# A change to a kernel

A Trainium2 kernel in Tile for eight cores. Each change is traced through the code before it is run; then its result is given, and at the end why.

## The inputs

From the reference program:

~~~python
D_MODEL = 1024
BATCH = 1
SEQ = 1024
DEPTH = 2
DEC_BATCH = 1
DEC_SEQ = 512
PAST_LEN = 128
N_META = 16
HEAD_DIM = 64
BLOCK = 128
WINDOW = 128
ROPE_THETA = 10000.0
EPS = 1e-6
NEG_INF = -1e30
A_WIDTH = D_MODEL // 2
A_HEADS = A_WIDTH // HEAD_DIM
A_KV_HEADS = A_HEADS // 4
A_GROUP = A_HEADS // A_KV_HEADS
B_WIDTH = D_MODEL - A_WIDTH
B_VDIM = 2 * HEAD_DIM
B_HEADS = B_WIDTH // B_VDIM
MIX_WIDTH = A_WIDTH + B_WIDTH
A_Q = A_HEADS * HEAD_DIM
A_KV = A_KV_HEADS * HEAD_DIM
B_QK = 2 * B_HEADS * HEAD_DIM
IN_SIZES = (A_Q, A_KV, A_KV, A_WIDTH, B_QK, B_QK, B_WIDTH, B_WIDTH)
IN_WIDTH = A_Q + 2 * A_KV + A_WIDTH + 2 * B_QK + 2 * B_WIDTH
kernel_name = 'hymba_style_window_gqa_diff_attn_encoder'
_drawn_inputs = setup_float32
def setup_float32(seed: int = 0) -> dict:
    key = jax.random.key(0)
    ks = jax.random.split(key, 14)
    f32 = jnp.float32
    return {
        'x_prompt': jax.random.normal(ks[0], (BATCH, SEQ, D_MODEL), f32),
        'x_sample': jax.random.normal(ks[1], (DEC_BATCH, DEC_SEQ, D_MODEL), f32),
        'meta_tokens': jax.random.normal(ks[2], (N_META, D_MODEL), f32),
        'w_in': jax.random.normal(ks[3], (DEPTH, D_MODEL, IN_WIDTH), f32) * D_MODEL ** -0.5,
        'w_out': jax.random.normal(ks[4], (DEPTH, MIX_WIDTH, D_MODEL), f32) * MIX_WIDTH ** -0.5,
        'pre_norm_g': 1.0 + 0.02 * jax.random.normal(ks[5], (DEPTH, D_MODEL), f32),
        'post_norm_g': 1.0 + 0.02 * jax.random.normal(ks[6], (DEPTH, D_MODEL), f32),
        'sink_logits': 0.5 * jax.random.normal(ks[7], (DEPTH, A_HEADS), f32),
        'lambda_q1': 0.1 * jax.random.normal(ks[8], (DEPTH, HEAD_DIM), f32),
        'lambda_k1': 0.1 * jax.random.normal(ks[9], (DEPTH, HEAD_DIM), f32),
        'lambda_q2': 0.1 * jax.random.normal(ks[10], (DEPTH, HEAD_DIM), f32),
        'lambda_k2': 0.1 * jax.random.normal(ks[11], (DEPTH, HEAD_DIM), f32),
        'subln_g': 1.0 + 0.02 * jax.random.normal(ks[12], (DEPTH, B_VDIM), f32),
    }
def setup_float32(seed=0):
    import zlib
    import numpy as np
    out = dict(_drawn_inputs(seed))
    spreads = {}
    factors = {}
    for name, (base, spread) in spreads.items():
        noise = np.random.default_rng([zlib.crc32(name.encode()), seed]).standard_normal(out[name].shape)
        drawn = base * np.exp(spread * noise) if base else spread * noise
        out[name] = __import__('jax').numpy.asarray(drawn.astype(out[name].dtype))
    for name, factor in factors.items():
        out[name] = (out[name] * factor).astype(out[name].dtype)
    return out
def setup_inputs():
    return {k: jnp.asarray(v).astype(jnp.bfloat16) for k, v in setup_float32(0).items()}
~~~

## The kernel

This version passes the check below. Parts that the changes do not touch are left out, as marked.

~~~python
import math
from contextlib import ExitStack
import numpy as np
import ml_dtypes
import concourse.bass as bass
from concourse import mybir
from concourse.libnrt import PhysicalAddress, get_dma_mask_from_physical, logical_to_physical_core_id
F32 = mybir.dt.float32
BF = mybir.dt.bfloat16
ALU = mybir.AluOpType
ACTF = mybir.ActivationFunctionType
AX = mybir.AxisListType
# ... lines 13 to 15 left out
T = 196
# ... lines 17 to 24 left out
def _tables():
    inv = 1.0 / (10000.0 ** (np.arange(0, 64, 2, dtype=np.float32) / 64))
    out = np.zeros((8, 128, 2, T), np.float32)
# ... lines 28 to 62 left out
def emit(tc, ins, outs, tabs, safe, flag):
    tab_d, cst_d, mm_d = tabs
    nc = tc.nc
    V, A, P, G = nc.vector, nc.scalar, nc.tensor, nc.gpsimd
# ... lines 67 to 69 left out
    def after(d, trig):
        tc.add_manual_dep(
            d.ins, trig.ins.name,
            mybir.DependencyInfo(mybir.DependencyClass.Sync, mybir.DependencyReason.DATA),
            reason="dma order")
    with tc.sbuf_pool(name="const", bufs=1) as cp, \
# ... lines 76 to 86 left out
        with tc.manual_schedule():
            ends = {}
            def open_gather():
                ends["P"] = wp.tile([128, 8, 1024], BF, name="ea", tag="w_aq")
                ends["S"] = wp.tile([64, 8, 1024], BF, name="eb", tag="w_ag") if safe else wp.tile([128, 4, 1024], BF, name="eb", tag="w_bk")
                shared = [ends["P"][:], ends["S"][:]] + ([] if safe else [oka[:]])
                return stack.enter_context(tc.collective(replica_groups=GROUPS, shared_outs=shared, sems=4))
            def gather(cc, i, src, dst, whole, out):
# ... lines 95 to 99 left out
                for arm in tc.SwitchCoreId([mybir.EngineType.Pool, mybir.EngineType.SP], n=512):
# ... lines 101 to 106 left out
                    cc.remote_dma(dst(rank), src, remote_sem=cc.sems[i], pid=pa.pnc, routing_id=arm.pa.rid, dma_engine_mask=masks_[rank])
# ... lines 108 to 157 left out
            tab = cp.tile([128, 2, T], F32, name="tab")
# ... lines 159 to 169 left out
            W = {}
            def load_w(l, nm):
                off, n = w_specs[nm]
                if nm in ("aq", "ag"):
                    W[nm[1], l] = wp.tile([128, 8, 1024], BF, name=f"w_{nm}{l}", tag=f"w_{nm}")
                if nm[1] in "qg":
                    lo = 512 * (nm[0] == "b")
                    t = W[nm[1], l][:, :, lo:lo + 512]
                else:
                    t = wp.tile([128, 8, n], BF, name=f"w_{nm}{l}", tag=f"w_{nm}")
                src = w_in[l].rearrange("(k p) c -> p k c", p=128)
                W[nm, l] = t
                return [nc.sync.dma_start(out=t[:, :, :], in_=src[:, :, off:off + n])]
# ... lines 183 to 187 left out
            for nm in ("kv", "bk", "aq", "bv", "bq"):
                load_w(0, nm)
# ... lines 190 to 194 left out
            for i, nm in enumerate(("lambda_q1", "lambda_k1", "lambda_q2", "lambda_k2")):
                nc.gpsimd.dma_start(out=lamv[:, i, :], in_=ins[nm].rearrange("l d -> (l d)").partition_broadcast(128))
# ... lines 197 to 235 left out
            PAs = {s: ap.tile([128, FS[s] // 16 if s == "P" else 4, 3, 128], BF, name=f"PA{s}") for s in "PS"}
# ... lines 237 to 239 left out
            def newT(d, nm, s, l, bufs=2):
                d[s] = dp.tile([128, 8, FS[s]], BF, name=f"{nm}{s}{l}", tag=f"{nm}{s}", bufs=bufs)
                return d[s]
            for s, x, n in (("S", xb, 68), ("P", xa, 128)):
                F = FS[s]
                newT(xT, "xT", s, 0), newT(hT, "hT", s, 0), newT(sq, "sq", s, 0, 1)
                pt = acc(f"ptx{s}", BF)
                ptv = pt[:, 0:8 * F].rearrange("p (c t) -> p c t", t=F)
# ... lines 248 to 250 left out
                A.activation(sq[s][:], ptv, ACTF.Square)
                V.tensor_tensor(hT[s][:], ptv, g_b, ALU.mult)
                V.tensor_copy(xT[s][:], ptv)
            def rsqrt(out, in_, n, nparts=128, tmp=None):
                t = out if tmp is None else tmp
                A.activation(t, in_, ACTF.Ln, bias=epst[0:nparts, 0:1], scale=1.0 / n)
                A.activation(out, t, ACTF.Exp, scale=-0.5)
# ... lines 258 to 261 left out
            def small_vectors():
                vectors(16, 34)
                for l in range(2):
                    V.tensor_scalar(sublns[:, l:l + 1], vec[:, 32 + l:33 + l], 1.0 - lam_init[l], None, ALU.mult)
                lprod = cp.tile([128, 2, 2, 64], F32, name="lprod")
                V.tensor_tensor(lprod[:].rearrange("p a l d -> p a (l d)"), lamv[:, 0::2, :], lamv[:, 1::2, :], ALU.mult)
                lsum = cp.tile([128, 2, 2], F32, name="lsum")
                V.tensor_reduce(lsum[:].rearrange("p a l -> p (a l)"), lprod[:].rearrange("p a l d -> p (a l) d"), AX.X, ALU.add)
                A.activation(lsum[:], lsum[:], ACTF.Exp)
                V.tensor_tensor(nlam[:], lsum[:, 1, :], lsum[:, 0, :], ALU.subtract)
                for l in range(2):
                    V.tensor_scalar(nlam[:, l:l + 1], nlam[:, l:l + 1], -lam_init[l], None, ALU.add)
            for l in range(2):
# ... lines 275 to 299 left out
                def rope(src, n, outf, s, name):
                    F = FS[s]
                    raw = dp.tile([128, 4, F], BF, name=name + "raw", tag="raw" + s)
                    A.activation(raw[:, 0:n, :], src, ACTF.Copy)
# ... lines 304 to 314 left out
                if True:
                    nsem = [0]
                    def a2a(dst, src, pat="R p S f -> S p R f"):
                        sem = cc.sems[nsem[0]]
                        nsem[0] += 1
                        inc = cc.remote_dma_broadcast_einops(dst, src, remote_sem=sem, rearrange=pat)
                        cc.wait_inc(sem, inc, acquire=[dst])
                        return cc.last_trigger
                    done = {}
# ... lines 324 to 338 left out
                    def stage_bk(s):
                        t = proj(big(f"pbk{s}{l}")[:, 0, :], W["bk", l], 4, s)
                        def out_bk(t1, t2):
                            V.tensor_tensor(sndk[s][64:128, 0::2, :], t1[0:64], t2[0:64], ALU.add)
                            done["k", s] = V.tensor_tensor(sndk[s][64:128, 1::2, :], t1[64:128], t2[64:128], ALU.add)
                            a2a(K[s][:], sndk[s][:])
                        return rope(t, 4, out_bk, s, f"bk{s}{l}")
                    def stage_q(s, h):
                        nm = "aq" if h == 0 else "bq"
                        t = proj(big(f"pq{h}{s}{l}")[:, 0, :], W[nm, l], 4, s)
                        def out_q(t1, t2):
                            for e in range(2):
                                r = slice(64 * e, 64 * e + 64)
                                done["q" + str(h), s] = V.tensor_tensor(sndq[s][64 * h:64 * h + 64, e::2, :], t1[r], t2[r], ALU.add)
# ... lines 353 to 355 left out
                    def stage_v(s):
# ... lines 357 to 365 left out
                        def fin():
                            if s == "S":
                                V.tensor_tensor(sbv[:, 0::2, :], tv, rstd[s].unsqueeze(1).to_broadcast([128, 4, F]), ALU.mult)
                                done["v", s] = V.tensor_copy(sbv[:, 1::2, :], sbv[:, 0::2, :])
# ... lines 370 to 373 left out
                            A.activation(sv[:, :, :, 129:193], avt, ACTF.Copy, scale=rtk[s])
                            bvt = t[:, 0, :].rearrange("p (a d) -> p a d", d=128)
                            A.activation(sndv[:, 0::2, 0:128], bvt, ACTF.Copy, scale=rtk[s])
                            done["v", s] = V.tensor_copy(sndv[:, 1::2, 0:128], sndv[:, 0::2, 0:128])
# ... lines 378 to 380 left out
                    def stage_gate(s, h):
                        F = FS[s]
                        if h == 0:
                            gate[s] = dp.tile([128, 8, F], BF, name=f"gate{s}{l}", tag=f"gate{s}", bufs=1)
                        t = proj(big(f"pg{h}{s}{l}")[:, 0, :], W["ag" if h == 0 else "bg", l], 4, s)
                        F = FS[s]
                        def fin(split=False):
                            z = dp.tile([128, 4, F], BF, name=f"z{s}{l}{h}", tag="z" + s)
                            e = dp.tile([128, 4, F], F32, name=f"e{s}{l}{h}", tag="e" + s, bufs=1)
                            V.tensor_tensor(z[:], t, rstd[s].unsqueeze(1).to_broadcast([128, 4, F]), ALU.mult)
                            V.tensor_scalar(e[:], z[:], -40.0, None, ALU.max)
                            A.activation(e[:], e[:], ACTF.Exp, scale=-1.0)
                            A.activation(e[:], e[:], ACTF.Ln, bias=epst[:, 1:2])
                            sg = dp.tile([128, 4, F], BF, name=f"sg{s}{l}{h}", tag="sg" + s)
                            def fin1():
                                A.activation(sg[:], e[:], ACTF.Exp, scale=-1.0)
                                return fin2
                            def fin2():
                                V.tensor_tensor(gate[s][:, 4 * h:4 * h + 4, :], sg[:], z[:], ALU.mult)
                            return fin1 if split else fin1()
                        return fin
# ... lines 402 to 404 left out
                    def unpack(dst, src, n):
                        V.tensor_copy(dst[:, 0:512].rearrange("p (r t) -> p r t", t=64), src[0:n, :, 0:64])
                        V.tensor_copy(dst[:, 512:640].rearrange("p (r t) -> p r t", t=16), src[0:n, :, 52:68])
# ... lines 408 to 411 left out
                    def operands_S():
                        for j0, n in ((0, 4), (4, 1)):
                            pt = acc(f"pvt{l}{j0}", BF)
                            ptv = pt[:].rearrange("p (c t) -> p c t", t=256)
# ... lines 416 to 419 left out
                            if j0 == 0:
                                A.activation(VBs[:, 0:4, 0:128], ptv[:, :, 0:128], ACTF.Copy)
# ... lines 422 to 443 left out
                    def put(s, half, dst0, dst1, src, rl, n):
# ... lines 445 to 452 left out
                        done["o" + half, s] = m
                    def send_o(s, half):
                        dst = (ra if half == "A" else rb)[s]
                        return a2a(dst[0:128 if s == "P" else 64], so[half, s][:])
# ... lines 457 to 474 left out
                    def maxima(h, s):
# ... lines 476 to 481 left out
                        pt = misc(f"pmx{h}{s}{l}", BF)
                        ptv = pt[:].rearrange("p (c t) -> p c t", t=128)
# ... lines 484 to 493 left out
                        if h == "A":
                            esq[s] = dp.tile([128, 8], F32, name=f"esq{s}{l}", tag="esq")
                            A.activation(esq[s][:, 0:nb], mb[:, 0:nb], ACTF.Exp, scale=-SC, bias=sinkf[:, l:l + 1])
# ... lines 497 to 499 left out
                    def steps_A(s):
                        nb = NB[s]
                        ro = 0 if s == "P" else 8
                        so["A", s] = dp.tile([128 if s == "P" else 64, 8, 64], BF, name=f"soA{s}{l}", tag=f"soA{s}", bufs=1)
# ... lines 504 to 515 left out
                        def scores(j0):
# ... lines 517 to 528 left out
                            A.activation(PA[:, j0:j0 + 2].rearrange("p j d t -> p j (d t)"), t[:, :, 0:384], ACTF.Exp, scale=SC)
# ... lines 530 to 533 left out
                        def scores_m():
# ... lines 535 to 542 left out
                            A.activation(PAm[:], t[:, 0:ng, :].rearrange("p a t -> p (a t)"), ACTF.Exp, scale=SC)
# ... lines 544 to 557 left out
                    def steps_B(s):
                        nb = NB[s]
                        ro = 12 if s == "P" else 20
                        so["B", s] = dp.tile([128 if s == "P" else 64, 8, 128], BF, name=f"soB{s}{l}", tag=f"sndq{s}" if s == "P" else "soBS", bufs=1)
                        ntile = (nb + 2) // 3
                        accs, first, pbs = {}, {}, {}
                        def scores(j):
                            if safe and j == 0:
                                maxima("B", s)
                            t = big(f"sb{l}{s}{j}")
                            for h in range(nb // 4):
                                if safe and j == nb:
                                    meta_scores(t[:, h, :], "B", s, 4 * h)
                                else:
                                    P.matmul(t[:, h, :], ksrc(s, j), qsrc("B", s, 4 * h, 4 * h + 4), start=True, stop=True)
                                for i in range(4):
                                    submax(t[:, h, 128 * i:128 * i + 128], "B", s, 4 * h + i)
                            pb = dp.tile([128, 1024], BF, name=f"pb{l}{s}{j}", tag="pb", bufs=3)
                            A.activation(pb[:, 0:nb * 128], t[:, 0:nb // 4, :].rearrange("p a t -> p (a t)"), ACTF.Exp, scale=SC)
                            pbs[j] = pb
                        def outputs(j):
                            for b in range(nb):
                                g, i = divmod(b, 3)
                                if j == 0 and i == 0:
                                    accs[g] = acc(f"ob{l}{s}{g}")
                                m = P.matmul(accs[g][:, 129 * i:129 * i + 129], pbs[j][:, 128 * b:128 * b + 128], vsrc("B", s, j),
                                             start=(j == 0 and i == 0), stop=(j == nb), skip_group_check=True)
                                if j == nb and (i == 2 or b == nb - 1):
                                    n = i + 1
                                    v = accs[g][:, 0:129 * n].rearrange("p (b c) -> p b c", c=129)
                                    rl = rls[:, ro + 3 * g:ro + 3 * g + n]
                                    V.reciprocal(rl, v[:, :, 128])
                                    put(s, "B", 3 * g, 3 * g + n, v[:, :, 0:128], rl, n)
                            if j == nb:
                                send_o(s, "B")
                        return [(lambda j=j: scores(j), lambda j=j: outputs(j)) for j in range(nb + 1)]
                    def pipeline(steps, extra={}):
                        for i in range(len(steps) + 2):
                            if i < len(steps):
                                steps[i][0]()
                            if i in extra:
                                extra[i]()
                            if i >= 2:
                                steps[i - 2][1]()
                    def step_metas():
                        groups = []
                        esm = es if not safe else dp.tile([16, 4], F32, name="esm", tag="esm")
                        def safe_scores():
# ... lines 606 to 609 left out
                            for p in range(2):
                                ms = misc(f"ms{p}")
                                col = gi = 0
                                for h, w in (("B", 129), ("A", 65)):
                                    for s in "PS":
# ... lines 615 to 617 left out
                                        for j in (range(NB[s] + 1) if h == "B" else (0, NB[s])):
# ... lines 619 to 627 left out
                                            tl.append((j, col))
                                            col += 16
                                        gi += 1
                                        if p == 1:
                                            groups.append((h, w, s, tl))
                                if p == 0:
                                    pt = acc("pmxm", BF)
                                    ptv = pt[:].rearrange("p (c t) -> p c t", t=128)
# ... lines 636 to 642 left out
                                    A.activation(esm[:], mbm[:], ACTF.Exp, scale=-SC, bias=sinkf[0:16, l:l + 1])
                            A.activation(PQ[:, 0:288], ms[:, 0:288], ACTF.Exp, scale=SC)
                        def scores():
# ... lines 646 to 649 left out
                            for h, w in (("B", 129), ("A", 65)):
                                for s in "PS":
# ... lines 652 to 654 left out
                                    for j in (range(NB[s] + 1) if h == "B" else (0, NB[s])):
                                        P.matmul(ms[:, col:col + 16], ksrc(s, j), qm, start=True, stop=True)
                                        tl.append((j, col))
                                        col += 16
                                    groups.append((h, w, s, tl))
                            A.activation(PQ[:, 0:288], ms[:, 0:288], ACTF.Exp, scale=SC)
# ... lines 661 to 688 left out
                    def owner_diff(s):
                        n = FS[s] if (l == 0 or s == "P") else 64
                        b = rb[s]
                        dd = dp.tile([128, 4, 128], F32, name=f"dd{l}{s}", tag="dd", bufs=1)
                        V.scalar_tensor_tensor(dd[0:n], b[0:n, 1::2, :], nlam[0:n, l:l + 1], b[0:n, 0::2, :], ALU.mult, ALU.add)
                        dsq = dp.tile([128, 4, 128], F32, name=f"dsq{l}{s}", tag="dsq", bufs=1)
                        A.activation(dsq[0:n], dd[0:n], ACTF.Square)
                        dss = dp.tile([128, 4], F32, name=f"dss{l}{s}", tag="dss")
                        dn = dp.tile([128, 4, 128], BF, name=f"dn{l}{s}", tag="dn")
                        ow[s] = dn
                        def fin():
                            V.tensor_reduce(dss[0:n], dsq[0:n], AX.X, ALU.add)
                            rsqrt(dss[0:n], dss[0:n], 128, n)
                            return lambda: V.tensor_tensor(dn[0:n], dd[0:n], dss[0:n].unsqueeze(2).to_broadcast([n, 4, 128]), ALU.mult)
                        return fin
                    def owner_TA(s):
                        n = 128
                        og[s] = dp.tile([128, 8, FS[s]], BF, name=f"og{s}{l}", tag=f"og{s}", bufs=1)
                        pt = misc(f"pta{s}{l}", BF)
                        ptv = pt[:].rearrange("p (c t) -> p c t", t=128)
                        a2 = ra[s][0:n].rearrange("p r d -> p (r d)")
                        for c in range(4):
                            P.transpose(ptv[:, c, 0:n], a2[:, 128 * c:128 * c + 128], ident[0:n, 0:n])
                        return lambda: V.tensor_tensor(og[s][:, 0:4, 0:n], ptv[:, 0:4, 0:n], gate[s][:, 0:4, 0:n], ALU.mult)
                    def owner_TB(s):
                        n = 128
                        pt = misc(f"ptb{s}{l}", BF)
                        ptv = pt[:].rearrange("p (c t) -> p c t", t=128)
                        for c in range(4):
                            P.transpose(ptv[:, c, 0:n], ow[s][0:n, c, :], ident[0:n, 0:n])
                        return lambda: V.scalar_tensor_tensor(og[s][:, 4:8, 0:n], ptv[:, 0:4, 0:n], sublns[:, l:l + 1], gate[s][:, 4:8, 0:n], ALU.mult, ALU.mult)
                    def owner_T(s):
                        n = FS[s] if (l == 0 or s == "P") else 64
                        og[s] = dp.tile([128, 8, FS[s]], BF, name=f"og{s}{l}", tag=f"og{s}", bufs=1)
                        pt = misc(f"pt{s}{l}", BF)
                        ptv = pt[:].rearrange("p (c t) -> p c t", t=128)
                        a2 = ra[s][0:n].rearrange("p r d -> p (r d)")
                        for c in range(4):
                            P.transpose(ptv[:, c, 0:n], a2[:, 128 * c:128 * c + 128], ident[0:n, 0:n])
                        for c in range(4):
                            P.transpose(ptv[:, 4 + c, 0:n], ow[s][0:n, c, :], ident[0:n, 0:n])
                        def fin():
                            V.tensor_tensor(og[s][:, 0:4, 0:n], ptv[:, 0:4, 0:n], gate[s][:, 0:4, 0:n], ALU.mult)
                            V.scalar_tensor_tensor(og[s][:, 4:8, 0:n], ptv[:, 4:8, 0:n], sublns[:, l:l + 1], gate[s][:, 4:8, 0:n], ALU.mult, ALU.mult)
                        return fin
                    class Out:
                        def __init__(self, s, l=l):
                            self.s, self.l, self.F = s, l, FS[s] if l == 0 else 64
                            F = self.F
                            self.sq = dp.tile([128, 8, F], BF, name=f"sqo{s}{l}", tag=f"sq{s}", bufs=1)
                            self.pog = dp.tile([128, 8, F], BF, name=f"pog{s}{l}", tag=f"pog{s}", bufs=1)
                            if s == "S":
                                t = big(f"po{s}{l}")
                                self.banks = [t[:, b, 0:4 * F].rearrange("p (c t) -> p c t", t=F) for b in range(2)]
                            else:
                                self.banks = [acc(f"po{s}{l}{b}")[:].rearrange("p (c t) -> p c t", t=F) for b in range(2)]
                        def mm(self, k0, k1):
                            for k in range(k0, k1):
                                for c in range(8):
                                    P.matmul(self.banks[c // 4][:, c % 4, :], W["out", self.l][:, k, 128 * c:128 * c + 128], og[self.s][:, k, 0:self.F],
                                             start=(k == 0 and c % 4 == 0), stop=(k == 7), skip_group_check=True)
                        def evac(self):
                            for b in range(2):
                                c = slice(4 * b, 4 * b + 4)
                                g0 = 16 + 8 * self.l + 4 * b
                                A.activation(self.sq[:, c, :], self.banks[b], ACTF.Square)
                                V.tensor_tensor(self.pog[:, c, :], self.banks[b], vec[:, g0:g0 + 4].unsqueeze(2).to_broadcast([128, 4, self.F]), ALU.mult)
                        def total(self):
                            s, l, F = self.s, self.l, self.F
                            pso = misc(f"pso{s}{l}")
                            for c in range(8):
                                P.matmul(pso[:, 0:F], ones, self.sq[:, c, :], start=(c == 0), stop=(c == 7))
                            rs2f = dp.tile([128, F], F32, name=f"rs2f{s}{l}", tag=f"rs2f{s}", bufs=1)
                            self.rs = dp.tile([128, F], BF, name=f"rs2{s}{l}", tag=f"rs2{s}", bufs=1)
                            rsqrt(self.rs[:], pso[:, 0:F], 1024, tmp=rs2f[:])
                            return self.fin
                        def fin(self):
                            s, l, F = self.s, self.l, self.F
                            xo, x1 = xT[s], newT(xT, "xT", s, l + 1)
                            if l == 0:
                                newT(hT, "hT", s, 1), newT(sq, "sq", s, 1, 1)
                            for c in (slice(0, 4), slice(4, 8)):
                                V.tensor_tensor(self.pog[:, c, :], self.pog[:, c, :], self.rs[:].unsqueeze(1).to_broadcast([128, 4, F]), ALU.mult)
                                V.tensor_tensor(x1[:, c, 0:F], self.pog[:, c, :], xo[:, c, 0:F], ALU.add)
                                if l == 0:
                                    A.activation(sq[s][:, c, :], x1[:, c, :], ACTF.Square)
                                    V.tensor_tensor(hT[s][:, c, :], x1[:, c, :], vec[:, 8 + c.start:8 + c.stop].unsqueeze(2).to_broadcast([128, 4, F]), ALU.mult)
                    x1s = {}
                    def to_tokens(dst, s):
                        n = 128 if s == "P" else 64
# ... lines 779 to 785 stand in the diff
                        t = [acc(f"py{h}") for h in range(2)]
                        def mms(h, k0):
                            for k in range(k0, k0 + 4):
                                P.matmul(t[h][:], og["P"][:, k, :], wo[:, k, 512 * h:512 * h + 512], start=(k == 0), stop=(k == 7))
                        mms(0, 0), mms(1, 0)
# ... lines 791 to 798 stand in the diff
                        for h in range(2):
                            A.activation(jk[:, 512 * h:512 * h + 512], t[h][:], ACTF.Square, accum_out=yss[:, h:h + 1])
                        V.tensor_tensor(yss[:, 0:1], yss[:, 0:1], yss[:, 1:2], ALU.add)
                        rsqrt(yss[:, 0:1], yss[:, 0:1], 1024)
                        def half(h):
                            c = slice(512 * h, 512 * h + 512)
                            if h == 0:
                                V.scalar_tensor_tensor(yn[:, c], t[h][:], yss[:, 0:1], pgb[:, c], ALU.mult, ALU.mult)
                                A.activation(jk[:, 512:1024], t[1][:], ACTF.Copy, scale=yss[:, 0:1])
                            else:
                                V.tensor_tensor(yn[:, c], jk[:, c], pgb[:, c], ALU.mult)
                            V.tensor_tensor(ys["P"][:, c], yn[:, c], x1s["P"][:, c], ALU.add)
                        return half
                    def run(items):
                        pend = []
                        for it in list(items) + [None] * 3:
                            new = [it() if it else None]
                            pend = [f for f in [g() for g in pend] + new if callable(f)]
                    def k_(f, *a):
                        return lambda: f(*a)
                    def with_loads(f, args, key, *loads):
                        def go():
                            g = f(*args)
                            def h():
                                r = g()
                                for nm in loads:
                                    for d in (load_wout(l) if nm == "out" else load_w(l, nm)):
                                        after(d, done[key])
                                return r
                            return h
                        return go
                    attn = steps_A("S") + steps_B("S")
                    if l == 0:
                        prenorm("S"), prenorm("P")
                        def opS():
                            unpack_S()
                            operands_S()
                            A.activation(es[:], sinkt[:], ACTF.Exp)
                        run([k_(stage_kv, "S"), k_(stage_kv, "P"), k_(stage_bk, "S"), k_(stage_bk, "P"),
                             k_(stage_q, "S", 0), k_(stage_q, "P", 0), with_loads(stage_v, ("S",), ("v", "S"), "ag"), k_(stage_v, "P"),
                             k_(stage_q, "S", 1), opS])
# ... lines 840 to 847 stand in the diff
                            pend.append(stage_gate("P", 0))
                            flush()
                        def flush():
                            pend[:] = [f for f in [g() for g in pend] if callable(f)]
                        gp = {}
                        def at(k, f):
# ... lines 854 to 861 stand in the diff
                            after(load_w(1, nm)[0], done["oB", "P"])
                        ogA = owner_TA("P")
                        g1 = g1(True)
                        ogA()
                        d = owner_diff("P")
                        stack.close()
                        opened.append(open_collective(1))
                        g1 = g1()
                        oS = Out("S")
                        oS.mm(0, 8)
# ... lines 872 to 881 stand in the diff
                        oP.evac()
                    else:
                        prenorm("S")
                        run([k_(stage_kv, "S"), k_(stage_bk, "S"), (lambda oP=oP: oP.total()), k_(stage_q, "S", 0), k_(stage_v, "S"), k_(stage_q, "S", 1)])
                        prenorm("P")
                        def q0P():
                            g = stage_q("P", 0)
                            def fin():
                                unpack_S()
                                g()
                            return fin
                        run([k_(stage_kv, "P"), k_(stage_bk, "P"), q0P, with_loads(stage_v, ("P",), ("v", "P"), "ag"), operands_S])
                        last = with_loads(stage_q, ("P", 1), ("q1", "P"), "bg")()
                        def loads1():
                            for d in load_wout(1):
                                after(d, done["oB", "S"])
                        x1s["P"] = ap.tile([128, 1024], BF, name="x1P", tag="xa")
                        attn += steps_A("P") + steps_B("P")
                        pend = []
                        def gates_S():
                            pend.append(stage_gate("S", 0))
                            pend.append(stage_gate("S", 1))
                            flush()
                        def flush():
                            pend[:] = [f for f in [g() for g in pend] if callable(f)]
                        gp = {}
                        def at(k, f):
                            def go():
# ... lines 910 to 917 stand in the diff
                        eb, ea = ends["S"], ends["P"]
                        g1 = stage_gate("P", 1)
                        g1 = g1(True)
                        d = owner_diff("P")
                        g1 = g1()
                        oS = Out("S")
                        oS.mm(0, 8)
# ... lines 925 to 934 stand in the diff
                        oS.fin()
                        ys["S"] = ap.tile([64, 1024], BF, name="yS", tag="xb")
                        half = pyA(lambda: to_tokens(ys["S"], "S"))
                        if safe:
                            gather(cc, 1, ys["S"][:], None, eb[:], outs[1][0].rearrange("(r p) d -> p r d", p=64))
                        else:
                            gather(cc, 1, ys["S"][:], lambda r: eb[64 * (r % 2):64 * (r % 2) + 64, r // 2, :], eb[:], outs[1][0].rearrange("(a q) d -> q a d", q=128))
                        for i in range(2):
                            half(i)
                            c = slice(512 * i, 512 * i + 512)
                            gather(cc, 2 * i, ys["P"][:, c], lambda r: ea[:, r, c], ea[:, :, c], outs[0][0].rearrange("(r p) d -> p r d", p=128)[:, :, c])
                        if not safe:
                            count()
            stack.close()
~~~

## The check

Each version is built for the chip and then run in the instruction-level simulator with its race detector on. The run must end, and the outputs must be finite and agree with the reference within bounds. A version can fail by a data race, a semaphore race, a deadlock, NaN or inf, wrong values, a read of memory that it has not written, or a refusal by the build. The simulator fills memory that was never written with NaN and refuses most reads of bytes that still belong to an earlier tile. Tile gives a tile its slot at its first write; tiles of one tag take their slots in the order in which the code first writes them, while other ready work may be reordered; a deadlock over slots is found when the kernel is built. The race detector takes semaphore waits and drains, with what follows from them, as order. Queue order serves between TensorE's matmuls and transposes, except in the row-tile case below; on another engine it does not order a compute instruction's write after an earlier compute instruction's read, whatever the distance. It also counts as data races, when nothing orders them, two engines on one PSUM bank and 32-partition quadrant, reads included; two matmuls from different row tiles of one tiling mode into one bank and quadrant; and two Pool instructions in which different Q7 cores both read or both write the same 16 partitions, the cores being counted from each operand's start partition. A wait on an engine's compute instruction covers its earlier compute instructions. Most reads of SBUF or PSUM bytes last written under another tensor's name are refused, padding included.

## Change 1, to the kernel above

~~~diff
--- before.py
+++ after.py
@@ -779,7 +779,7 @@
                         pt = acc("x1t" + s, BF)
                         for c in range(8):
                             P.transpose(pt[0:n, 128 * c:128 * c + 128], xT[s][:, c, 0:n], ident)
-                        A.activation(dst[:], pt[0:n, :], ACTF.Copy)
+                        V.tensor_copy(dst[:], pt[0:n, :])
                     def out1():
                         wo = W["out", 1]
                         ys["P"] = ap.tile([128, 1024], BF, name="yP")
@@ -791,8 +791,8 @@
                         return lambda hook: out1b(t, mms, hook)
                     def out1b(t, mms, hook):
                         mms(0, 4)
+                        hook()
                         mms(1, 4)
-                        hook()
                         yss = dp.tile([128, 2], F32, name="yss", tag="yss")
                         jk = dp.tile([128, 1024], BF, name="jkP", tag="pb", bufs=3)
                         yn = dp.tile([128, 1024], BF, name="ynP", tag="yn", bufs=1)
@@ -840,8 +840,8 @@
                         last = with_loads(stage_q, ("P", 1), ("q1", "P"), "bg", "out")()
                         def loads1():
                             for nm in ("kv", "bk", "aq"):
-                                after(load_w(1, nm)[0], done["oB", "S"])
-                        attn += steps_A("P") + step_metas() + steps_B("P")
+                                after(load_w(1, nm)[0], done["oA", "P"])
+                        attn += step_metas() + steps_A("P") + steps_B("P")
                         pend = []
                         def gates_a():
                             pend.append(stage_gate("S", 0))
@@ -854,8 +854,8 @@
                             def go():
                                 gp[k] = f()
                             return go
-                        pipeline(attn, {0: last, 1: gates_a, 3: flush, 10: loads1, 12: lambda: pend.append(stage_gate("S", 1)), 13: flush,
-                                        14: lambda: (flush(), small_vectors()), 16: at("d", lambda: owner_diff("S")()), 17: lambda: gp["d"](),
+                        pipeline(attn, {0: last, 1: gates_a, 3: flush, 8: small_vectors, 11: lambda: pend.append(stage_gate("S", 1)), 12: flush,
+                                        13: flush, 16: loads1, 17: at("d", lambda: owner_diff("S")()), 18: lambda: gp["d"](),
                                         20: at("T", k_(owner_T, "S")), 21: lambda: gp["T"]()})
                         g1 = stage_gate("P", 1)
                         for nm in ("bv", "bq"):
@@ -872,10 +872,10 @@
                         d = d()
                         g1()
                         d()
-                        oS.evac()
                         oP = Out("P")
                         oP.mm(0, 4)
                         owner_TB("P")()
+                        oS.evac()
                         oS.total()
                         oP.mm(4, 8)
                         oS.fin()
@@ -910,8 +910,8 @@
                                 gp[k] = f()
                             return go
                         pipeline(attn, {0: last, 8: gates_S, 9: flush, 10: lambda: (flush(), loads1()), 12: lambda: to_tokens(x1s["P"], "P"),
-                                        13: at(0, k_(stage_gate, "P", 0)), 14: at(0, lambda: gp[0]()), 15: lambda: gp[0](),
-                                        18: at("d", lambda: owner_diff("S")()), 19: lambda: (gp["d"](), owner_TA("P")()), 20: at("T", k_(owner_T, "S")),
+                                        13: at(0, k_(stage_gate, "P", 0)), 14: at(0, lambda: gp[0]()), 15: lambda: (gp[0](), at("d", lambda: owner_diff("S")())()),
+                                        16: lambda: gp["d"](), 19: lambda: owner_TA("P")(), 20: at("T", k_(owner_T, "S")),
                                         21: lambda: gp["T"]()})
                         stack.close()
                         cc = open_gather()
@@ -925,10 +925,9 @@
                         d = d()
                         g1()
                         d()
+                        pyA = out1()
+                        owner_TB("P")()
                         oS.evac()
-                        pyA = out1()
-                        ogB = owner_TB("P")
-                        ogB()
                         if not safe:
                             check(cc)
                         oS.total()
~~~

### Trace

1. Diff, in order.
 - Hunk 1: `to_tokens` copies PSUM `x1t` (tag acc, BF) to `dst` on VectorE instead of ScalarE.
 - Hunk 2: in `out1b`, `hook()` moves before `mms(1, 4)`.
 - Hunk 3: layer 0 `attn` puts `step_metas()` before `steps_A("P")`, and `loads1` hangs on `done["oA", "P"]`.
 - Hunk 4: the layer 0 extras are renumbered: `small_vectors` 8, gate S1 at 11, flushes 12 and 13, `loads1` 16, owner_diff 17 and 18.
 - Hunk 5: layer 0 `oS.evac()` moves behind `oP.mm(0, 4)` and `owner_TB("P")()`.
 - Hunk 6: layer 1 owner_diff S moves from 18/19 to 15/16.
 - Hunk 7: layer 1 `oS.evac()` moves behind `out1()` and `owner_TB("P")()`.

2. Hunk 1, legality. `V.tensor_copy(dst[:], pt[0:n, :])` reads bf16 from PSUM and writes bf16 SBUF. The Trainium skill's PSUM page lets VectorE read any dtype there at a multiple of its element size; the 4-byte rule concerns writes into PSUM, and this writes SBUF. Shapes: P gives 128 x 1024 into `x1P` [128, 1024]; S gives 64 x 1024 into `yS` [64, 1024]. All 8 transposes fill columns 0 to 1023, so no unwritten byte is read. There is one tensor input, so no second PSUM operand. The copy only changes engine; the tile accesses are still recorded, so the waits follow from them.

3. Hunk 2. Inside `out1b`: `mms(0, 4)` finishes py0, then the hook transposes `xT["S"]` into `acc("x1tS")`, then `mms(1, 4)` finishes py1. Does the transpose between the halves of the py1 group destroy its partial sum? A 2-byte transpose clears written-bits of its own bank only, and x1t is another live acc tile, hence another bank. Does x1t find a slot? py0 and py1 are both held in either order, because `A.activation(jk..., t[h][:], ...)` reads both later. `steps_B("P")` has `ntile = (8 + 2) // 3 = 3` accs open at once, so acc has at least three slots: py0, py1, x1t. The VectorE copy reads the x1t bank while TensorE writes py1's bank; the banks differ. This closes.

4. The hook's source. `xT["S"]` is written by `oS.fin()`, which stands before `pyA(lambda: to_tokens(ys["S"], "S"))`. `ys["S"]` is made just before `pyA`. The gather of `ys["S"][:]` comes after `pyA` returns, so it sees the VectorE copy as writer.

5. Hunk 3, counting. NB is 4 for S and 8 for P, by `PAs` with 4 and 128//16 slots. `steps_B` returns nb + 1: 5 and 9. `steps_A` takes two j per score (`PA[:, j0:j0 + 2]`) plus `scores_m`, so 3 and 5 on that reading; its return line is left out. With one step for `step_metas` (return also left out): A-S 0-2, B-S 3-7, metas 8, A-P 9-13, B-P 14-22. `pipeline` runs scores i, extra i, outputs i-2. The passing `10: loads1` with `done["oB", "S"]` fits: step 7 outputs at i=9.

6. Is `done["oA", "P"]` set when `loads1` runs at 16? The last A-P step is 13, with outputs at i=15, so the key exists. Were metas two steps, the last outputs would come at i=16, after the extra; an earlier `put` for A-P might or might not have set it. The old text put owner_diff S at 16, right after one metas step's outputs at 15, which fits one step. The printed lines do not refute it.

7. `loads1` at 16 loads kv, bk, aq of layer 1. Their last layer 0 readers are the stages of `run` and the projection that `stage_q` issues when `last` is made, before the pipeline (bq shares the q tile), so the old tiles are free well before. `load_w(1, "bq")` needs `W["q", 1]`, created by aq at 16; it runs after the pipeline.

8. Metas early: do their operands exist? They use `ksrc(s, j)` and the meta queries for both sequences from `Q[h, "S"]`, whose exchanges are issued in `run`, before the pipeline. V of S comes from `operands_S` in `opS`, before the pipeline; V of P was staged in `run`. `es` is written in `opS`; in safe mode `esm` is filled inside the metas' own scores. Slots: at i=8 B-S holds accs g=0 and 1 (`ntile = 6 // 3 = 2`), and safe `pmxm` takes the third. It is read and freed inside scores. B-S closes at i=9, before metas outputs at 10 and A-P outputs from 11.

9. Could moving metas mix semaphores? `a2a` takes `cc.sems[nsem[0]]` and increments, so each exchange keeps a semaphore of its own; the numbers shift identically on all eight cores because they run the same trace. The number of exchanges is unchanged. Metas outputs now precede owner_diff S (10 against 17), so all rows 0:68 of `rb["S"]` have been sent for before they are read.

10. Hunk 4. `small_vectors` at 8 writes `nlam`, `sublns` and `vec` columns 16 up. First readers: owner_diff at 17, owner_T at 21, `evac` after the pipeline. Sources are early DMAs. The body of `vectors` is left out. Gate S1: 11 appends fin, 12 runs it and keeps fin2, 13 runs fin2 into `gate["S"][:, 4:8]`, read at 21. Its `big` tile is held across the scores of i=12; layer 1 has that shape at 13 and 14 with B-P scores between. The scores of 11 free their slot through their exponential, issued before 12, so no cycle arises.

11. owner_diff: 17 stores what fin returns, 18 multiplies into `dn`, 20 transposes `ow["S"]`. This is in order.

12. Hunk 5. `Out("S")` sits in `big`, `Out("P")` in two accs, `owner_TB` in misc. Holding `po` in big longer: nothing between takes big. `oP.mm(0, 4)` needs og P chunks 0-3, from `ogA()`; TB needs dn P, from the second `d()`. `oS.total()` still follows evac and reads a written `sq`. Tags sqS and pogS keep their order, since tile() alone takes no slot.

13. Hunk 6. At 15, `gp[0]()` is fin2 of the P gate (13 stage, 14 fin), then `at("d", ...)()` runs owner_diff S and its fin, storing the last lambda; 16 calls it. `rb["S"]` comes from the exchange issued at i=9 on every core, so the VectorE wait at 15 depends on no later send. `dd` and `dsq` (bufs=1) are free again before owner_diff P. At 19 `owner_TA("P")()` runs once with its returned multiply; `ra["P"]` was sent at i=14 and gate P half 0 finished at 15.

14. Hunk 7. `out1()` runs mms(0,0) and mms(1,0) on og P chunks 0-3, written at 19. TB writes chunks 4-7 before `pyA`. `evac` then reads big banks completed by `oS.mm(0, 8)`, and total follows. No bank is shared.

15. Weighing. No fault is certain or shown possible by printed lines. The riskiest change is `loads1` on `done["oA", "P"]`, closed by `if i >= 2: steps[i - 2][1]()` reaching step 13 at i=15 under the counted lengths. The riskiest new access is the x1t transpose and VectorE copy amid the py1 group, closed by its own acc tile. The remaining doubt lies in the left-out metas outputs and `vectors`. The forecast is a pass.

Verdict before the run: it passes the check (chance of passing: 81 in 100).

### Result

The version passed the check.

## Why change 1 passed

A near version read memory that it had not written, or went out of bounds:

~~~text
concourse.bass_interp.WorkerFailure: Worker process crashed during simulation: 1 (exit code 1), 2 (exit code 1), 3 (exit code 1), 4 (exit code 1), 5 (exit code 1)
Worker 1 raised RuntimeError: Attempt to read data for sbuf tensor gateP1_2174 (id: 232) accessed memory that's potentially conflicting with
- gateP0_742 (line 384, id: 102)
~~~

From that version to this one:

~~~diff
--- before.py
+++ after.py
@@ -911,6 +911,6 @@
                             return go
                         pipeline(attn, {0: last, 8: gates_S, 9: flush, 10: lambda: (flush(), loads1()), 12: lambda: to_tokens(x1s["P"], "P"),
-                                        13: at(0, k_(stage_gate, "P", 0)), 14: at(0, lambda: gp[0]()), 15: lambda: gp[0](),
-                                        15: at("d", lambda: owner_diff("S")()), 16: lambda: gp["d"](), 19: lambda: owner_TA("P")(), 20: at("T", k_(owner_T, "S")),
+                                        13: at(0, k_(stage_gate, "P", 0)), 14: at(0, lambda: gp[0]()), 15: lambda: (gp[0](), at("d", lambda: owner_diff("S")())()),
+                                        16: lambda: gp["d"](), 19: lambda: owner_TA("P")(), 20: at("T", k_(owner_T, "S")),
                                         21: lambda: gp["T"]()})
                         stack.close()
~~~

The near version broke in the layer 1 `pipeline` dictionary. Extra 15 must do two things: finish half 0 of the P gate, and start `owner_diff("S")`. The line `15: lambda: (gp[0](), at("d", lambda: owner_diff("S")())())` does both under one key.

The gate runs in three stages. Extra 13 stores `fin`, extra 14 runs it and stores `fin2`, and extra 15 runs `fin2`, which writes `gate["P"][:, 0:4, :]`. At 19 `owner_TA("P")()` reads that half through `gate[s][:, 0:4, 0:n]`, so the write precedes the read.

The near version wrote `15:` twice. By the Python rule, a later equal key in a dict literal replaces the earlier value, so `15: lambda: gp[0]()` vanished and half 0 was never written. The message says that reading `gateP1_2174` touched bytes conflicting with `gateP0_742`. Both tiles come from tag `gateP` with `bufs=1`. No write of the layer 1 tile precedes 19, since half 1 is finished after the pipeline. The message names the tiles, not the instruction. Of the printed reads of this tile, only the product in `owner_TA` takes half 0; `owner_TB` takes half 1, after `g1()` has written it.

On a chip. No chip run of this version is shown, and a pass in the simulator leaves that open.

The trace in hindsight. The forecast was right. Step 13 decided it: it ran `gp[0]()` at 15 as `fin2` and set that against the gate read at 19. Step 15 ranked `loads1` and the x1t transpose as the riskiest changes, while the near version's run points to the merged entry at 15, which step 13 had closed without noting the dictionary key. Steps 5, 6, 8, 9, 10 and 13 rest partly on left-out lines: the return values of `steps_A` and `step_metas`, the metas outputs and the body of `vectors`. The pass settles that `done["oA", "P"]` existed when `loads1` ran, and for the simulator, on the executed path, that the early metas and `small_vectors` met written operands.

To carry over. When callbacks are moved within a dict literal keyed by step number, check that every key occurs once, and that each staged closure still runs through to the one that writes the tile before its first reader.
